# A change to a kernel

A Trainium2 kernel in raw Bass. Each change is traced through the code before it is run; then its result is given, and at the end why.

## The inputs

From the reference program:

~~~python
D_MODEL = 1024
BATCH = 1
SEQ = 512
DEPTH = 2
GRID_W = 64
CTX_LEN = 256
N_MIXERS = 2
N_ATTN_LAYERS = (DEPTH + 1) // 2
N_GLA_LAYERS = DEPTH // 2
ALPHA = (2.0 * DEPTH) ** 0.25
BETA = (8.0 * DEPTH) ** -0.25
LN_EPS = 1e-5
DIFF_HEADS = 8
DIFF_HEAD_DIM = D_MODEL // DIFF_HEADS // 2
Q_BLOCK = 128
ROPE_BASE = 10000.0
ROT_FREQS = DIFF_HEAD_DIM // 4
GLA_HEADS = 4
GLA_DK = D_MODEL // 2 // GLA_HEADS
GLA_DV = D_MODEL // GLA_HEADS
GLA_GATE_RANK = 16
GLA_TAU = 16.0
GLA_CHUNK = 64
N_EXPERTS = 16
N_GROUPS = 4
EXPERTS_PER_GROUP = N_EXPERTS // N_GROUPS
TOP_K = 2
D_EXPERT = D_MODEL // 2
MOE_BLOCK = 128
kernel_name = 'hybrid_diffattn_gla_grouped_moe_prefix'
_drawn_inputs = setup_inputs
def setup_inputs(seed: int = 0) -> dict:
    key = jax.random.key(seed)
    ks = jax.random.split(key, 24)
    def nrm(k, shape, scale):
        return jax.random.normal(k, shape, jnp.float32) * scale
    dk_tot = GLA_HEADS * GLA_DK
    dv_tot = GLA_HEADS * GLA_DV
    return {
        'x': nrm(ks[0], (BATCH, SEQ, D_MODEL), 1.0),
        'c': nrm(ks[1], (BATCH, D_MODEL), 1.0),
        'ctx': nrm(ks[2], (BATCH, CTX_LEN, D_MODEL), 1.0),
        'c_ctx': nrm(ks[3], (D_MODEL,), 1.0),
        'ada_w': nrm(ks[4], (DEPTH, D_MODEL, 6 * D_MODEL), D_MODEL ** -0.5),
        'ada_b': nrm(ks[5], (DEPTH, 6 * D_MODEL), 0.02),
        'ln_g': 1.0 + nrm(ks[6], (DEPTH, 2, D_MODEL), 0.02),
        'ln_b': nrm(ks[7], (DEPTH, 2, D_MODEL), 0.02),
        'attn_w_qkv': nrm(ks[8], (N_ATTN_LAYERS, D_MODEL, 3 * D_MODEL), D_MODEL ** -0.5),
        'attn_w_o': nrm(ks[9], (N_ATTN_LAYERS, D_MODEL, D_MODEL), BETA * D_MODEL ** -0.5),
        'attn_lambda': nrm(ks[10], (N_ATTN_LAYERS, 4, DIFF_HEAD_DIM), 0.1),
        'attn_subln_g': 1.0 + nrm(ks[11], (N_ATTN_LAYERS, 2 * DIFF_HEAD_DIM), 0.02),
        'gla_w_in': nrm(ks[12], (N_GLA_LAYERS, D_MODEL, 2 * dk_tot + 2 * dv_tot), D_MODEL ** -0.5),
        'gla_wg_down': nrm(ks[13], (N_GLA_LAYERS, 2, D_MODEL, GLA_GATE_RANK), D_MODEL ** -0.5),
        'gla_wg_up': nrm(ks[14], (N_GLA_LAYERS, 2, GLA_GATE_RANK, dk_tot), GLA_GATE_RANK ** -0.5),
        'gla_bg': nrm(ks[15], (N_GLA_LAYERS, 2, dk_tot), 0.1),
        'gla_norm_g': 1.0 + nrm(ks[16], (N_GLA_LAYERS, GLA_DV), 0.02),
        'gla_w_o': nrm(ks[17], (N_GLA_LAYERS, dv_tot, D_MODEL), BETA * dv_tot ** -0.5),
        'router_w': nrm(ks[18], (D_MODEL, N_EXPERTS), D_MODEL ** -0.5),
        'router_b': nrm(ks[19], (N_EXPERTS,), 0.01),
        'moe_w_gate': nrm(ks[20], (DEPTH, N_EXPERTS, D_MODEL, D_EXPERT), D_MODEL ** -0.5),
        'moe_w_up': nrm(ks[21], (DEPTH, N_EXPERTS, D_MODEL, D_EXPERT), D_MODEL ** -0.5),
        'moe_w_down': nrm(ks[22], (DEPTH, N_EXPERTS, D_EXPERT, D_MODEL), BETA * D_EXPERT ** -0.5),
    }
def setup_inputs(seed=0):
    import zlib
    import numpy as np
    out = dict(_drawn_inputs(seed))
    spreads = {}
    factors = {'attn_subln_g': 4.037, 'gla_bg': 2.956, 'gla_norm_g': 5.367}
    for name, (base, spread) in spreads.items():
        noise = np.random.default_rng([zlib.crc32(name.encode()), seed]).standard_normal(out[name].shape)
        drawn = base * np.exp(spread * noise) if base else spread * noise
        out[name] = jnp.asarray(drawn.astype(out[name].dtype))
    for name, factor in factors.items():
        out[name] = (out[name] * factor).astype(out[name].dtype)
    return out
~~~

## The kernel

This version passes the check below. Parts that the changes do not touch are left out, as marked.

~~~python
from contextlib import ExitStack
import math
import numpy as np
import concourse.bass as bass
from concourse import mybir
ALU = mybir.AluOpType
ACT = mybir.ActivationFunctionType
F32 = mybir.dt.float32
I32 = mybir.dt.int32
AX = mybir.AxisListType
P = 128
D = 1024
KC = D // P
SEQ, CTX = 512, 256
TOK = SEQ + CTX
LT, CT = SEQ // P, CTX // P
NT = LT + CT
ALPHA = 4.0 ** 0.25
EPS = 1e-5
HEADS, HD = 8, 64
# ... lines 21 to 29 left out
MAXB = [(TOK * 2 + NE * (P - 1)) // P, (SEQ * 2 + NE * (P - 1)) // P]
NBMAX = TOK // P
TILES = [NT, LT]
STREAM = [("ada", 0, j) for j in range(4)]
# ... lines 34 to 40 left out
GLA0 = len(STREAM)
# ... lines 42 to 65 left out
LAYER0_COUNTS = {
# ... lines 67 to 69 left out
    "turn_use": 12,
    "y_mm": 6,
# ... lines 72 to 77 stand in the diff
    "y_all": 1,
    "scat": 192,
    "slot_ld": 16,
    "mask": 1,
    "rank_mm": 1,
    "xfin": 6,
# ... lines 84 to 98 stand in the diff
def constants():
    ident = np.eye(P, dtype=np.float32)
# ... lines 101 to 130 left out
def build(nc, a, out, consts, dumps=None):
    dumps = dumps or {}
    stack = ExitStack()
    with stack:
        def sb(name, cols, dt=F32, parts=P):
            return stack.enter_context(nc.sbuf_tensor(name, [parts, cols], dt))
        def sem(name):
            return stack.enter_context(nc.semaphore(name))
        def dram(name, shape, dt=F32):
            return nc.dram_tensor(name, shape, dt, kind="Internal").ap()
        ring = sb("ring", RING * SLOT)
        A0, A1, A2, A3 = (sb(f"arena{i}", NT * D) for i in range(4))
# ... lines 143 to 149 stand in the diff
        rowc = cst[:, 4 * P:4 * P + 64]
        kmul, jrow, sgn, tidf = rowc[:, 0:NBMAX], rowc[:, 8:36], rowc[:, 40:56], rowc[:, 56:56 + NT]
        modd = dram("mod_rows", [2, 2, 6 * D])
        hfd = [dram(f"ffn_in{l}", [TILES[l] * P, D]) for l in range(2)]
        ypad = [dram(f"expert_out{l}", [(MAXB[l] + 2) * P, D]) for l in range(2)]
        tokd = [dram(f"slot_token{l}", [P * 28, 1], I32) for l in range(2)]
        xsave = dram("x_between_layers", [SEQ, D])
        cur = [0]
        def take(n):
            cur[0] += n
            return sm[:, cur[0] - n:cur[0]]
        c_raw, c_act = take(16), take(16)
        modc = [take(32) for _ in range(2)]
        st_a = [take(16) for _ in range(4)]
# ... lines 164 to 170 stand in the diff
        rb = take(16)
        bstot, etot = take(24), take(12)
# ... lines 173 to 182 left out
        zfill = idx32[:, 160:188]
# ... lines 184 to 186 left out
        ring_ld = [sem(f"ring_loaded{i}") for i in range(RING)]
        ring_used = sem("ring_used")
        const_ld, x_ld, silu_c = sem("const_loaded"), sem("x_loaded"), sem("silu_c_done")
# ... lines 190 to 214 stand in the diff
        xst = A1[:, :].rearrange("p (t n) -> p t n", t=NT)
        X = [A2[:, :].rearrange("p (t n) -> p t n", t=NT), A1[:, :].rearrange("p (t n) -> p t n", t=NT)]
        qT = A2[:, 0:4 * TOK].rearrange("p (h t) -> p h t", h=4)
        kT = A2[:, 4 * TOK:8 * TOK].rearrange("p (h t) -> p h t", h=4)
        vA = A3[:, 0:NT * 512].rearrange("p (t n) -> p t n", t=NT)
        PR = [A3[:, NT * 512 + i * 2 * TOK:NT * 512 + (i + 1) * 2 * TOK].rearrange("p (m k) -> p m k", m=2) for i in range(2)]
        qraw = [A3[:, NT * 512 + i * 512:NT * 512 + (i + 1) * 512] for i in range(2)]
        rtmp = A3[:, NT * 512 + 1024:NT * 512 + 1536]
        aT = [U[:, i * TOK:(i + 1) * TOK].rearrange("p (k q) -> p k q", k=NT) for i in range(2)]
        squares = U[:, 2 * TOK:2 * TOK + P]
        oall = A1[:, :].rearrange("p (t n) -> p t n", t=NT)
        adat = [A3[0:2, 4096 + i * 512:4096 + (i + 1) * 512] for i in range(2)]
        adab = [A3[0:2, 5120 + i * 512:5120 + (i + 1) * 512] for i in range(2)]
        oT = [A0[:, i * D:(i + 1) * D].rearrange("p (c t) -> p c t", c=KC) for i in range(2)]
        HF = [A0[:, (2 + i) * D:(3 + i) * D] for i in range(2)]
        scf, shf = A0[:, 4 * D:5 * D], A0[:, 5 * D:6 * D]
        gm, lng, lnb, Z = (A3[:, i * D:(i + 1) * D] for i in range(4))
        lamv = A3[:, 0:4 * HD]
        RT = A1[:, 4096:6144]
        xrow = A0[:, 0:D]
        xT = A0[:, D:2 * D].rearrange("p (c t) -> p c t", c=KC)
        gsil, gate = A0[:, 2 * D:2 * D + FE], A0[:, 2 * D + FE:3 * D]
        gT = A0[:, 3 * D:3 * D + FE].rearrange("p (c t) -> p c t", c=4)
        ysb = A0[:, 4 * D:5 * D]
# ... lines 239 to 245 stand in the diff
        R1 = A2[:, 0:LT * D].rearrange("p (t n) -> p t n", t=LT)
        QK = A3[:, 0:4096].rearrange("p (h k t) -> p h k t", h=GH, k=2)
# ... lines 248 to 250 left out
        W0, W1 = slot(GLA0 + 6), slot(GLA0 + 7)
# ... lines 252 to 291 left out
        def _(sp):
# ... lines 293 to 301 left out
            def store_row(n):
                _, l, j = STREAM[ADA_ITEMS[n]]
                sp.wait_ge(ada_row, n + 1)
                sp.dma_start(modd[l][:, j * 512:(j + 1) * 512], adat[n % 2]).then_inc(ada_st[n % 2], 16)
            def free(p):
                q = before(p)
                kind, l, j = STREAM[q]
                if kind == "moe":
                    if j % 3 == 0:
                        v = sp.value_load(inclI[0:1, j // 3:j // 3 + 1], min_val=1, max_val=64)
                        sp.wait_ge(L[l]["yd_mm"], v)
                elif kind == "gap":
                    sp.wait_ge(S["go_mm"], 16)
                elif kind == "wo":
                    last = turns(l).index(("o", TILES[l] - 1))
                    sp.wait_ge(L[l]["turn_use"], after(l, "turn_use", last + 1))
                else:
                    sp.wait_ge(ring_used, used_value(q))
# ... lines 320 to 324 left out
            def issue(p):
                if p >= RING:
                    free(p)
                sp.dma_start(slot(p), src_of(p) if STREAM[p][0] != "moe" else None).then_inc(ring_ld[SLOT_OF[p]], 16)
            def issue_expert(l, e_static, e):
# ... lines 330 to 333 left out
                for i, w in enumerate((uw, gw)):
                    src = w[:, bass.ds(e, 1), :].rearrange("p e n -> p (e n)")
                    sp.dma_start(slot(p + i), src).then_inc(ring_ld[SLOT_OF[p + i]], 16)
                src = dw[:, bass.ds(e, 1), :, :].rearrange("p e c n -> p (e c) n")
                sp.dma_start(slot(p + 2).rearrange("p (c n) -> p c n", c=4), src).then_inc(ring_ld[SLOT_OF[p + 2]], 16)
            load_bias(0)
            load_bias(1)
            for p in range(RING):
                issue(p)
                if p == 1:
                    for t in range(NT):
                        src = a["x"][0][t * P:(t + 1) * P, :] if t < LT else a["ctx"][0][(t - LT) * P:(t - LT + 1) * P, :]
                        sp.dma_start(xst[:, t, :], src).then_inc(x_ld, 16)
# ... lines 347 to 352 stand in the diff
                        sp.wait_ge(S["o_ev"], 48)
                        load_bias(4)
                        load_bias(5)
                    if p == GLA0:
                        sp.wait_ge(S["rope_done"], 16)
                        sp.dma_start(cs[:, :], consts[:, 4 * P + 64 + 2 * SEQ:NCONST]).then_inc(S["mask_ld"], 16)
# ... lines 359 to 362 left out
                sp.wait_ge(L[l]["tbl"], 1)
                with sp.Fori(1, NE // 2) as m:
                    for par in range(2):
                        v = sp.value_load(inclI[0:1, bass.ds(2 * m - 2 + par, 1)], min_val=1, max_val=64)
                        sp.wait_ge(L[l]["yd_mm"], v)
                        issue_expert(l, 2 + par, 2 * m + par)
        @block.tensor
        def _(pe):
# ... lines 371 to 383 left out
                mm.then_inc(ring_used, 1)
            def transpose_x(l):
# ... lines 386 to 405 stand in the diff
                if hg:
                    pe.wait_ge(S["o_ev"], NT * 4 * hg)
# ... lines 408 to 444 left out
                pe.wait_ge(S["v_mm"], NT * (hg + 1))
# ... lines 446 to 628 left out
            for n in range(18, 24):
                ada(n)
# ... lines 631 to 638 stand in the diff
                if h == 0:
                    ring_wait(p)
                w = slot(p).rearrange("p (c n) -> p c n", c=KC)
                if i >= 2:
                    pe.wait_ge(S["gq_ev"], i - 1)
                for c in range(KC):
                    mm = pe.matmul(bank[i % 2][:, :], w[:, c, h * P:(h + 1) * P], hT[:, c, 0:SEQ], start=(c == 0), stop=(c == KC - 1))
                mm.then_inc(S["gq_mm"], 1)
                if part:
                    if h >= 2:
                        pe.wait_ge(S["gk_ev"], h - 1)
# ... lines 650 to 652 left out
                    mm.then_inc(S["gk_mm"], 1)
                if h == 3:
                    pe.wait_ge(S["gq_mm"], i + 1)
                    if part:
                        pe.wait_ge(S["gk_mm"], 4)
                    pe.sem_inc(ring_used, 1)
            pe.wait_ge(S["gw_ld"], 64)
            pe.wait_ge(S["wz"], 2)
            pe.wait_ge(S["gq_ev"], 8)
# ... lines 662 to 665 left out
            mm.then_inc(S["gd_mm"], 1)
            pe.wait_ge(S["gd_ev"], 1)
            pe.wait_ge(S["gk_ev"], 4)
            def project(n):
# ... lines 670 to 674 left out
                if n >= 2:
                    pe.wait_ge(S["gv_ev"], n - 1)
                for c in range(KC):
                    mm = pe.matmul(bank[6 + n % 2][:, :], hT[:, c, t * P:(t + 1) * P], w[:, c, :], start=(c == 0), stop=(c == KC - 1))
                mm.then_inc(S["gv_mm"], 1)
                if n + 1 == len(vr_tiles) or vr_tiles[n + 1][0] != j:
                    pe.wait_ge(S["gv_mm"], n + 1)
# ... lines 682 to 753 left out
            for h in range(GH):
# ... lines 755 to 771 left out
                if h == 0:
                    pe.wait_ge(S["gv_ev"], len(vr_tiles))
# ... lines 774 to 783 left out
        def _(act):
            cnt = [0]
            def link(ins):
                cnt[0] += 1
                ins.then_inc(S["act"], 1)
                act.wait_ge(S["act"], cnt[0])
# ... lines 790 to 801 stand in the diff
            for hg in range(2):
                if hg:
                    act.wait_ge(S["o_mm"], NT * 4 * hg)
                for i in range(8 * hg, 8 * hg + 8):
# ... lines 806 to 810 left out
                    act.activation(qraw[i % 2], bank[i % 2][:, :], ACT.Copy).then_inc(S["qraw"], 1)
                    act.activation(dst[:, hb, SEQ:TOK], bank[2 + i % 2][:, 0:CTX], ACT.Copy).then_inc(S["ctx_ev"], 1)
                for t in range(NT):
                    act.wait_ge(S["v_mm"], NT * hg + t + 1)
                    act.activation(vA[:, t, :], bank[6 + t % 2][:, :], ACT.Copy).then_inc(S["v_ev"], 1)
                units = attn_units()
                scale = float(HD) ** -0.5
                def probs(k):
# ... lines 819 to 827 left out
                    if t < LT:
                        for m in range(2):
                            act.activation(PR[k % 2][:, m, 0:SEQ], (b0, b1)[m][:, :], ACT.Exp, bias=st[:, 4 + m:5 + m],
                                           scale=scale, accum_out=st[:, 6 + 2 * m:7 + 2 * m])
                    for m in range(2):
                        src = b2[:, m * CTX:(m + 1) * CTX] if t < LT else (b0, b1)[m][:, 0:CTX]
                        ins = act.activation(PR[k % 2][:, m, SEQ:TOK], src, ACT.Exp,
                                             bias=st[:, 4 + m:5 + m], scale=scale, accum_out=st[:, 7 + 2 * m:8 + 2 * m])
# ... lines 836 to 873 left out
            act.wait_ge(S["init"], 1)
            act.activation(rstd, ss, ACT.Sqrt, bias=epst, scale=1.0 / P).then_inc(S["rms_sqrt"], 1)
            def mixer_out(l):
                q = turns(l)
                for k in range(len(q)):
# ... lines 879 to 881 left out
                    act.activation(oT[k % 2][:, 0:4, :], bank[2][:, :].rearrange("p (c t) -> p c t", c=4), ACT.Copy)
                    act.activation(oT[k % 2][:, 4:8, :], bank[3][:, :].rearrange("p (c t) -> p c t", c=4), ACT.Copy
                                   ).then_inc(L[l]["turn_ev"], 1)
# ... lines 885 to 891 stand in the diff
            def moe(l):
                E = L[l]
                act.wait_ge(E["tbl"], 1)
                nb = act.value_load(inclI[0:1, NE - 1:NE], min_val=2, max_val=MAXB[l] + 1)
                def turned(j):
                    act.wait_ge(E["xt"], j + 1)
                    act.activation(xT[:, 4:8, :], bank[1][:, :].rearrange("p (c t) -> p c t", c=4), ACT.Copy).then_inc(E["xt_a"], 1)
                act.sem_inc(E["y_a"], 1)
                act.dma_start(ypad[l][(MAXB[l] + 1) * P:, :], X[l][:, 0, :]).then_inc(E["y_st"], 16)
                turned(0)
                with act.Fori(0, MAXB[l]) as j:
                    with act.If(j + 1 < nb):
# ... lines 904 to 909 left out
                        act.activation(ysb[:, 0:512], bank[5][:, :], ACT.Copy).then_inc(E["y_a"], 1)
                        act.wait_ge(E["y_a"], j + 2)
                        act.wait_ge(E["y_v"], j + 2)
                        act.dma_start(ypad[l][bass.ds(j * P, P), :], ysb).then_inc(E["y_st"], 16)
# ... lines 914 to 922 stand in the diff
            for i in range(8):
                part, h = divmod(i, 4)
                act.wait_ge(S["gq_mm"], i + 1)
                act.activation(QK[:, h, part, :], bank[i % 2][:, :], ACT.Copy, scale=(DK ** -0.5 if part == 0 else 1.0)
                               ).then_inc(S["gq_ev"], 1)
                if part:
                    act.wait_ge(S["gk_mm"], h + 1)
                    act.activation(KX[:, h, :], bank[2 + i % 2][:, 0:CTX], ACT.Copy).then_inc(S["gk_ev"], 1)
            act.wait_ge(S["gd_mm"], 1)
            act.activation(gdT[0:64, 0:SEQ], bank[0][0:64, :], ACT.Copy)
            act.activation(gdT[0:64, SEQ:TOK], bank[1][0:64, 0:CTX], ACT.Copy).then_inc(S["gd_ev"], 1)
            inv = 1.0 / TAU
            def project(n):
                j, t = vr_tiles[n]
                if j == 4 and t == 0:
                    act.wait_ge(S["xsave_st"], 16 * LT)
                act.wait_ge(S["gv_mm"], n + 1)
                dst = (V1 if j < 4 else R1)[:, t, (j % 2) * 512:(j % 2 + 1) * 512]
                act.activation(dst, bank[6 + n % 2][:, :], ACT.Copy if j < 4 else ACT.Silu).then_inc(S["gv_ev"], 1)
            def log_sigmoid(h, part):
# ... lines 943 to 950 left out
                else:
                    link(act.activation(LS[:, :, :], LS[:, :, :], ACT.Exp, scale=-1.0))
                    act.activation(LS[:, :, :], LS[:, :, :], ACT.Ln, bias=1.0).then_inc(S["ls_exp"], 1)
            def level(h, k):
                n = 7 * h + k
                act.wait_ge(S["lv_arg"], n + 1)
                act.activation(LVB[n % 3], LVB[n % 3], ACT.Exp, scale=inv).then_inc(S["lv_exp"], 1)
            bias = lambda n: bstot[:, n:n + 1]
            def decay_context(h):
# ... lines 960 to 964 left out
                act.activation(KXG[:, 1, :], bb[:, SEQ:TOK], ACT.Exp, scale=-inv, bias=bias(ctot[h % 2] + 1)).then_inc(S["kc_exp"], 1)
# ... lines 966 to 998 left out
            for h in range(GH):
                for k in range(8):
# ... lines 1001 to 1009 left out
                    if h == 0:
                        for n in range(VR_CUT[k], VR_CUT[k + 1]):
                            project(n)
                        if k == 7:
                            act.wait_ge(S["gv_mm"], len(vr_tiles))
# ... lines 1015 to 1037 left out
            act.wait_ge(S["gss"], 16)
            act.activation(rstd[:, 0:16], ss[:, 0:16], ACT.Sqrt, bias=epst, scale=1.0 / DV).then_inc(S["rms_sqrt"], 1)
# ... lines 1040 to 1042 left out
        def _(v):
            cnt = [0]
            def link(ins):
                cnt[0] += 1
                ins.then_inc(S["dve"], 1)
                v.wait_ge(S["dve"], cnt[0])
            def ada(n):
# ... lines 1050 to 1054 left out
                if n >= 2:
                    v.wait_ge(ada_st[n % 2], 16 * (n // 2))
# ... lines 1057 to 1068 stand in the diff
            v.wait_ge(S["lam_ld"], 16)
            v.wait_ge(ada_row, 4)
            lv4 = lamv.rearrange("p (k d) -> p k d", k=4)
            for i in range(2):
                ins = v.tensor_tensor_reduce(out=Z[:, i * HD:(i + 1) * HD], in0=lv4[:, 2 * i, :], in1=lv4[:, 2 * i + 1, :], scale=1.0, scalar=0.0,
# ... lines 1074 to 1076 left out
            link(v.tensor_tensor(nlam, lam4[:, 3:4], lam4[:, 2:3], ALU.subtract))
# ... lines 1078 to 1080 left out
            for hg in range(2):
# ... lines 1082 to 1090 left out
                scale = float(HD) ** -0.5
                def maxes(k):
# ... lines 1093 to 1108 left out
                    v.tensor_scalar(st[:, 4:6], peak, -scale, None, ALU.mult).then_inc(S["maxed"], 1)
# ... lines 1110 to 1143 left out
            def rms_rows(l, between=()):
# ... lines 1145 to 1151 left out
                for t in range(n):
                    o = src[:, t, :].rearrange("p (h w) -> p h w", h=nh)
                    r = rstd[:, t * nh:(t + 1) * nh].unsqueeze(2).to_broadcast([P, nh, w])
                    link(v.tensor_tensor(o, o, r, ALU.mult))
                    g = normg[l].unsqueeze(1).to_broadcast([P, nh, w])
                    if t == 0:
                        v.wait_ge(L[l]["rows_ld"], after(l, "rows_ld", 16))
# ... lines 1159 to 1173 stand in the diff
                    if t == 0:
                        v.wait_ge(S["xres_ld"], 16 * (NT + (LT if l else 0)))
                    v.wait_ge(L[l]["rows2_ld"], after(l, "rows2_ld", 48 if t < LT else 64))
                    for h in range(2):
                        ins = v.tensor_tensor(Z[:, h * 512:(h + 1) * 512], bank[4 * (t % 2) + h][:, :], gm[:, h * 512:(h + 1) * 512], ALU.mult)
                    ins.then_inc(L[l]["z_done"], 1)
# ... lines 1180 to 1186 stand in the diff
            def route(l, between=None):
                n = TILES[l]
# ... lines 1189 to 1199 left out
                def rank4(s, r, t, groups):
                    s, r, t = (x.rearrange("p (g i) -> p g i", i=4) for x in (s, r, t))
                    link(v.memset(r, 0.0))
                    for d in range(1, 4):
                        link(v.tensor_tensor(t[:, :, 0:4 - d], s[:, :, 0:4 - d], s[:, :, d:4], ALU.is_ge))
# ... lines 1205 to 1210 stand in the diff
                link(v.scalar_tensor_tensor(tmp, rk, 2.0, sel, ALU.is_lt, ALU.mult))
                link(v.tensor_reduce(gs, tmp.rearrange("p (g i) -> p g i", i=4), AX.X, ALU.add))
# ... lines 1213 to 1216 left out
                g4 = gt.unsqueeze(2).to_broadcast([P, 4 * n, 4])
# ... lines 1218 to 1237 left out
            def route_2(l):
# ... lines 1239 to 1288 left out
                v.tensor_copy(inclI, incl).then_inc(E["tbl"], 1)
            def moe(l):
                E = L[l]
                v.wait_ge(E["tbl"], 1)
# ... lines 1293 to 1310 left out
                        v.wait_ge(E["y_st"], 16 * (j + 1))
                        v.tensor_copy(ysb[:, 512:1024], bank[6][:, :]).then_inc(E["y_v"], 1)
# ... lines 1313 to 1330 stand in the diff
            ada(14)
            ada(15)
            route(0, between=16)
            ada(17)
            route_2(0)
            for n in range(18, 24):
# ... lines 1337 to 1343 stand in the diff
                v.wait_ge(S["ls_exp"], h + 1)
                bg = bgc[:, 4 * d + h:4 * d + h + 1]
                v.tensor_scalar(gb[:, d, 0:SEQ], bank[2 * d][:, :], bg, 0.0, ALU.add, ALU.min)
                link(v.tensor_scalar(gb[:, d, SEQ:TOK], bank[2 * d + 1][:, 0:CTX], bg, 0.0, ALU.add, ALU.min))
                link(v.tensor_tensor(LS[:, d, :], gb[:, d, :], LS[:, d, :], ALU.subtract))
                for o, w in [(b * P, P) for b in range(4)] + [(SEQ, CTX)]:
# ... lines 1350 to 1352 left out
                    one = ones[:, 0:1].to_broadcast([P, w])
# ... lines 1354 to 1415 left out
            for h in range(GH):
# ... lines 1417 to 1427 left out
                if h == 0:
                    v.wait_ge(S["gv_mm"], len(vr_tiles))
# ... lines 1430 to 1443 left out
        def _(g):
            cnt = [0]
            def link(ins):
                cnt[0] += 1
                ins.then_inc(S["pool"], 1)
                g.wait_ge(S["pool"], cnt[0])
# ... lines 1450 to 1464 stand in the diff
                hb, dst = i % 4, (qT, kT)[(i % 8) // 4]
                g.wait_ge(S["qraw"], i + 1)
# ... lines 1467 to 1469 left out
            def row(l, s, vec):
                return bcast_row(modd[l][s, vec * D:(vec + 1) * D], D)
            def mixer_rows(l):
# ... lines 1473 to 1475 left out
                g.dma_start(normg[l], gsrc.unsqueeze(0).to_broadcast([P, w])).then_inc(E["rows_ld"], 16)
                g.dma_start(rwt, a["router_w"].rearrange("(p c) e -> p c e", c=KC)).then_inc(S["routerw_ld"], 16)
                for t in range(TILES[l]):
                    src = xsave[t * P:(t + 1) * P, :] if l else (
                        a["x"][0][t * P:(t + 1) * P, :] if t < LT else a["ctx"][0][(t - LT) * P:(t - LT + 1) * P, :])
                    g.dma_start(X[l][:, t, :], src).then_inc(S["xres_ld"], 16)
# ... lines 1482 to 1484 left out
                g.dma_start(gm, row(l, 0, 2)).then_inc(E["rows2_ld"], 16)
                g.dma_start(lng, bcast_row(a["ln_g"][l, 0], D)).then_inc(E["rows2_ld"], 16)
                g.dma_start(lnb, bcast_row(a["ln_b"][l, 0], D)).then_inc(E["rows2_ld"], 16)
# ... lines 1488 to 1490 left out
                g.dma_start(scf, row(l, 0, 4)).then_inc(E["lgk"], 16)
                g.dma_start(shf, row(l, 0, 3)).then_inc(E["lgk"], 16)
# ... lines 1493 to 1509 stand in the diff
                    g.dma_start(hfd[l][t * P:(t + 1) * P, :], hf).then_inc(E[f"hf_st{t % 2}"], 16)
                    if l == 0 and t == LT - 1:
                        g.wait_ge(E["z_done"], after(l, "z_done", LT))
# ... lines 1513 to 1523 stand in the diff
                g.wait_ge(E["scat"], after(l, "scat", 32 * n))
                g.dma_start(slotI, tokd[l].rearrange("(p j) o -> p (j o)", j=28)).then_inc(E["slot_ld"], 16)
# ... lines 1526 to 1528 left out
            def moe(l):
                E = L[l]
                n = TILES[l]
                nb = g.value_load(inclI[0:1, NE - 1:NE], min_val=2, max_val=MAXB[l] + 1)
                def passed():
                    g.sem_inc(S["passed"], 1)
                def gather(j):
                    g.tensor_copy(idxcur, slotI[:, bass.ds(j, 1)]).then_inc(E["idx"], 1)
                    g.wait_ge(E["idx"], j + 1)
                    passed()
                    g.indirect_dma_start(out=xrow, out_offset=None, in_=hfd[l],
                                         in_offset=bass.IndirectOffsetOnAxis(ap=idxcur, axis=0)).then_inc(E["gath"], 16)
                g.tensor_copy(idxcur, slotI[:, 0:1]).then_inc(E["idx"], 1)
                g.wait_ge(E["idx"], 1)
                g.indirect_dma_start(out=xrow, out_offset=None, in_=hfd[l],
                                     in_offset=bass.IndirectOffsetOnAxis(ap=idxcur, axis=0)).then_inc(E["gath"], 16)
                with g.Fori(0, MAXB[l]) as j:
                    with g.If(j + 1 < nb):
                        g.wait_ge(E["xt"], j + 1)
                        g.wait_ge(E["gath"], 16 * (j + 1))
                        gather(j + 1)
                g.wait_ge(E["gath"], 16 * nb)
                passed()
                with g.Fori(0, MAXB[l] + 1) as j:
                    with g.If(j + 1 >= nb):
                        g.dma_start(ypad[l][bass.ds(j * P, P), :], X[l][:, 0, :]).then_inc(E["yfill"], 16)
# ... lines 1555 to 1558 left out
                g.dma_start(lng, bcast_row(a["ln_g"][l, 1], D)).then_inc(E["rows3_ld"], 16)
                g.dma_start(lnb, bcast_row(a["ln_b"][l, 1], D)).then_inc(E["rows3_ld"], 16)
                g.wait_ge(E["y_all"], after(l, "y_all", 1))
                fills = g.value_load(countI[0:1, 1:2], min_val=16, max_val=16 * 28)
                g.wait_ge(E["yfill"], fills)
# ... lines 1564 to 1584 stand in the diff
                    if l:
                        g.dma_start(out[0][t * P:(t + 1) * P, :], x).then_inc(S["outst"], 16)
                    elif t < LT:
                        g.dma_start(xsave[t * P:(t + 1) * P, :], x).then_inc(S["xsave_st"], 16)
# ... lines 1589 to 1595 left out
            g.sem_inc(S["wz"], 1)
# ... lines 1597 to 1599 left out
            for d in range(2):
                g.dma_start(bgc[:, 4 * d:4 * d + 4], a["gla_bg"][0, d].rearrange("(h p) -> p h", p=P), allow_slow_non_contiguous=True).then_inc(S["bg_ld"], 16)
            g.wait_ge(S["bg_ld"], 32)
            g.sem_inc(S["wz"], 1)
            for n in range(7 * GH):
# ... lines 1605 to 1619 left out
                g.tensor_tensor(kk[:, :, 1, :], rbk, b[:, :, 1, :], ALU.subtract).then_inc(S["lv_arg"], 1)
            g.wait_ge(S["go_mm"], 16)
            g.wait_ge(S["go_ev"], 16)
            g.wait_ge(S["gss"], 16)
# ... lines 1624 to 1626 left out
            g.wait_ge(S["outst"], 16 * LT)
# ... lines 1628 to 1646 left out
~~~

## The check

Each version is built for the chip and then run in the instruction-level simulator with its race detector on. The run must end, and the outputs must be finite and agree with the reference within bounds. A version can fail by a data race, a semaphore race, a deadlock, NaN or inf, wrong values, a read of memory that it has not written, or a refusal by the build. The simulator fills memory that was never written with NaN and refuses most reads of bytes that still belong to an earlier tile.

## Change 1, to the kernel above

~~~diff
--- before.py
+++ after.py
@@ -72,6 +72,7 @@
     "z_done": 6,
     "bn": 6,
     "ln_sqrt": 6,
+    "ln_r": 6,
     "ln_n": 6,
     "hf_rdy": 6,
     "aff": 1,
@@ -84,15 +85,18 @@
     "z2_done": 6,
     "bn2": 6,
     "ln2_sqrt": 6,
+    "ln2_r": 6,
     "ln2_n": 6,
+    "ya_scaled": 6,
     "rows_ld": 16,
     "rows2_ld": 64,
     "rows3_ld": 64,
     "lgk": 64,
     "hf_st0": 48,
     "hf_st1": 48,
-    "ya_ld0": 96,
-    "ya_ld1": 96,
+    "ya_ld0": 64,
+    "ya_ld1": 64,
+    "ya_ld2": 64,
 }
 def after(l, name, v):
     return v + (LAYER0_COUNTS[name] if l else 0)
@@ -143,7 +147,7 @@
         cst = sb("cst", 4 * P + 64)
         cs = sb("cos_sin_or_masks", 8 * P)
         U = sb("union_small", 1792)
-        sm = sb("small", 368)
+        sm = sb("small", 372)
         idx32 = sb("idx32", 192, I32)
         bank = [stack.enter_context(nc.psum_tensor(f"bank{i}", [P, 512], F32)) for i in range(8)]
         ident, rot, tri, ones = (cst[:, i * P:(i + 1) * P] for i in range(4))
@@ -164,7 +168,7 @@
         lam4, nlam = take(4), take(1)
         ss = take(48)
         rstd = take(48)
-        bst, mv, sd = take(12), take(2), take(2)
+        bst, mv, sd, nmu = take(12), take(2), take(2), take(2)
         W2 = take(12)
         bgc = take(8)
         epst = take(1)
@@ -190,25 +194,25 @@
         ada_row = sem("ada_row_ready")
         adab_ld = [sem(f"ada_bias_loaded{i}") for i in range(2)]
         ada_st = [sem(f"ada_row_stored{i}") for i in range(2)]
-        modc_ld = [sem(f"mod_cols_loaded{l}") for l in range(2)]
-        xt_mm = [sem(f"x_transposed{l}") for l in range(2)]
-        ht_l = [sem(f"h_latent_ready{l}") for l in range(2)]
-        ht_c = [sem(f"h_context_ready{l}") for l in range(2)]
+        modc_ld = sem("mod_cols_loaded")
+        xt_mm = sem("x_transposed")
+        ht_l = sem("h_latent_ready")
+        ht_c = sem("h_context_ready")
         S = {}
         for n in ("proj_mm", "qraw", "rot_mm", "rope_cos", "rope_done", "ctx_ev", "v_mm", "v_ev",
                   "sc_mm", "sc_half", "maxed", "exped", "pmix", "at_mm", "at_ev_lo", "at_ev_hi", "o_mm", "o_ev",
                   "lam_ld", "lam_a", "lam_b", "rms_sqrt", "dve", "act", "pool",
                   "cs_ld", "xres_ld", "routerw_ld",
-                  "gq_mm", "gq_ev", "gk_mm", "gk_ev", "gv_mm", "gv_ev", "gd_mm", "gd_ev", "gr_ev",
+                  "gq_mm", "gq_ev", "gk_mm", "gk_ev", "gv_mm", "gv_ev", "gd_mm", "gd_ev",
                   "gw_ld", "gu_mm", "ls_exp", "ls_done", "lv_arg", "lv_exp", "lv_mul", "lv_mm", "lv_ev",
                   "tl_exp", "tl_done", "kc_exp", "kc_done", "kc_mm", "kc_ev", "st_mm", "st_ev", "off_mm", "off_ev", "go_mm", "go_ev",
-                  "gss", "wz", "pool_ld", "passed", "bg_ld", "xsave_st", "mask_ld", "init", "outst"):
+                  "gss", "wz", "router_b_ld", "passed", "bg_ld", "xsave_st", "mask_ld", "init", "outst", "tok_zero"):
             S[n] = sem(n)
         L = [{n: sem(n) for n in LAYER0_COUNTS}]
         L.append(dict(L[0]))
         for l in range(2):
             L[l].update({n: sem(f"{n}{l}") for n in (
-                "tbl", "tok_zero", "idx", "gath",
+                "tbl", "idx", "gath",
                 "xt", "xt_a", "xt_v", "g_mm", "u_mm", "silu", "gmul", "gt_mm", "gt_ev", "yd_mm", "y_a", "y_v", "y_st", "yfill")})
         block = stack.enter_context(nc.Block())
         hT = A0[:, :].rearrange("p (c t) -> p c t", c=KC)
@@ -239,7 +243,7 @@
         gbank = [bank[2][:, 0:256], bank[7][:, 0:256]]
         gtbank = [bank[4][:, 0:256], bank[2][:, 256:512]]
         YB = [A1, A2]
-        yab = [[YB[l][:, (2 * i + k) * D:(2 * i + k + 1) * D] for i in range(2) for k in range(2)] for l in range(2)]
+        yab = [[YB[l][:, (2 * i + k) * D:(2 * i + k + 1) * D] for i in range(3) for k in range(2)] for l in range(2)]
         normg = [U[:, 256:256 + P], U[:, 256:256 + DV]]
         rwt = U[:, 0:128].rearrange("p (c n) -> p c n", c=KC)
         V1 = A1[:, :].rearrange("p (t n) -> p t n", t=NT)
@@ -347,6 +351,8 @@
                     sp.dma_start(cs[:, :], consts[:, 4 * P + 64:4 * P + 64 + 2 * SEQ]).then_inc(S["cs_ld"], 16)
             for l in range(2):
                 for p in range(RING if l == 0 else GLA0, MOEBASE[l]):
+                    if p == GLA0 + 3:
+                        sp.wait_ge(L[0]["z2_done"], NT - 2)
                     if STREAM[p][0] != "gap":
                         issue(p)
                     if p == ADA_ITEMS[4] + RING - 1:
@@ -386,20 +392,20 @@
                 nl = X[0] if l else xst
                 for c in range(KC):
                     if c >= 3:
-                        pe.wait_ge(ht_l[l], c - 2)
-                        pe.wait_ge(ht_c[l], c - 2)
+                        pe.wait_ge(ht_l, KC * l + c - 2)
+                        pe.wait_ge(ht_c, KC * l + c - 2)
                     for t in range(NT):
                         b = bank[c % 3] if t < LT else bank[3 + c % 3]
                         o = (t % LT) * P
                         mm = pe.transpose(b[:, o:o + P], nl[:, t, :].rearrange("p (q c) -> p c q", c=KC)[:, c, :], ident)
-                    mm.then_inc(xt_mm[l], 1)
+                    mm.then_inc(xt_mm, 1)
             pe.wait_ge(const_ld, 48)
             for n in range(4):
                 ada(n)
             pe.wait_ge(x_ld, 16 * NT)
             transpose_x(0)
-            pe.wait_ge(ht_l[0], KC)
-            pe.wait_ge(ht_c[0], KC)
+            pe.wait_ge(ht_l, KC)
+            pe.wait_ge(ht_c, KC)
             k_blk = 0
             for hg in range(2):
                 base = 4 + 3 * hg
@@ -631,8 +637,8 @@
             moe(0)
             pe.wait_ge(L[0]["xfin"], NT)
             transpose_x(1)
-            pe.wait_ge(ht_l[1], KC)
-            pe.wait_ge(ht_c[1], KC)
+            pe.wait_ge(ht_l, 2 * KC)
+            pe.wait_ge(ht_c, 2 * KC)
             for i in range(8):
                 part, h = divmod(i, 4)
                 p = GLA0 + part
@@ -790,12 +796,12 @@
             act.wait_ge(const_ld, 48)
             act.activation(c_act, c_raw, ACT.Silu).then_inc(silu_c, 1)
             def context_h(l):
-                act.wait_ge(modc_ld[l], 16 * 4)
+                act.wait_ge(modc_ld, 16 * 4 * (l + 1))
                 mvv = modc[l].rearrange("p (v s c) -> p v s c", v=2, s=2)
                 for c in range(KC):
-                    act.wait_ge(xt_mm[l], c + 1)
+                    act.wait_ge(xt_mm, KC * l + c + 1)
                     act.activation(hT[:, c, SEQ:TOK], bank[3 + c % 3][:, 0:CTX], ACT.Identity,
-                                   bias=mvv[:, 0, 1, c:c + 1], scale=mvv[:, 1, 1, c:c + 1]).then_inc(ht_c[l], 1)
+                                   bias=mvv[:, 0, 1, c:c + 1], scale=mvv[:, 1, 1, c:c + 1]).then_inc(ht_c, 1)
             act.wait_ge(S["lam_a"], 1)
             act.activation(lam4[:, 2:4], lam4[:, 0:2], ACT.Exp).then_inc(S["lam_b"], 1)
             context_h(0)
@@ -885,7 +891,12 @@
                     if k and q[k - 1][0] == "o":
                         t = q[k - 1][1]
                         act.wait_ge(L[l]["bn"], after(l, "bn", t + 1))
+                        if t:
+                            act.wait_ge(L[l]["ln_n"], after(l, "ln_n", t))
                         act.activation(sd[:, 0:1], mv[:, 1:2], ACT.Sqrt, bias=epst).then_inc(L[l]["ln_sqrt"], 1)
+                        act.wait_ge(L[l]["ln_r"], after(l, "ln_r", t + 1))
+                        x = X[l][:, t, :]
+                        act.activation(x, x, ACT.Identity, bias=nmu[:, 0:1], scale=sd[:, 0:1]).then_inc(L[l]["ln_n"], 1)
                 n = TILES[l]
                 act.wait_ge(L[l]["turn_use"], after(l, "turn_use", len(turns(l))))
                 act.activation(RT[:, 208:208 + n * 16], bank[6][:, 0:n * 16], ACT.Sigmoid).then_inc(L[l]["aff"], 1)
@@ -914,9 +925,24 @@
                 stores = act.value_load(countI[0:1, 0:1], min_val=16, max_val=16 * 28)
                 act.wait_ge(E["y_st"], stores)
                 act.sem_inc(E["y_all"], 1)
-                for t in range(TILES[l]):
+                n = TILES[l]
+                def scale(t):
+                    ya = yab[l][2 * (t % 3)]
+                    name = f"ya_ld{t % 3}"
+                    act.wait_ge(E[name], after(l, name, 32 * (t // 3 + 1)))
+                    act.activation(ya, ya, ACT.Copy, scale=W2[:, t:t + 1]).then_inc(E["ya_scaled"], 1)
+                scale(0)
+                scale(1)
+                for t in range(n):
                     act.wait_ge(E["bn2"], after(l, "bn2", t + 1))
+                    if t:
+                        act.wait_ge(E["ln2_n"], after(l, "ln2_n", t))
                     act.activation(sd[:, 1:2], mv[:, 1:2], ACT.Sqrt, bias=epst).then_inc(E["ln2_sqrt"], 1)
+                    act.wait_ge(E["ln2_r"], after(l, "ln2_r", t + 1))
+                    x = X[l][:, t, :]
+                    act.activation(x, x, ACT.Identity, bias=nmu[:, 1:2], scale=sd[:, 1:2]).then_inc(E["ln2_n"], 1)
+                    if t + 2 < n:
+                        scale(t + 2)
             mixer_out(0)
             moe(0)
             context_h(1)
@@ -1057,12 +1083,12 @@
                 one = 1.0 if j in (2, 3, 8, 9) else 0.0
                 v.scalar_tensor_tensor(adat[n % 2], bank[7][0:2, :], one, adab[n % 2], ALU.add, ALU.add).then_inc(ada_row, 1)
             def latent_h(l):
-                v.wait_ge(modc_ld[l], 16 * 4)
+                v.wait_ge(modc_ld, 16 * 4 * (l + 1))
                 mvv = modc[l].rearrange("p (v s c) -> p v s c", v=2, s=2)
                 for c in range(KC):
-                    v.wait_ge(xt_mm[l], c + 1)
+                    v.wait_ge(xt_mm, KC * l + c + 1)
                     v.tensor_scalar(hT[:, c, 0:SEQ], bank[c % 3][:, :], mvv[:, 1, 0, c:c + 1], mvv[:, 0, 0, c:c + 1],
-                                    ALU.mult, ALU.add).then_inc(ht_l[l], 1)
+                                    ALU.mult, ALU.add).then_inc(ht_l, 1)
             v.memset(epst, EPS).then_inc(S["init"], 1)
             for n in range(4):
                 ada(n)
@@ -1159,15 +1185,15 @@
                     v.tensor_tensor(o, o, g, ALU.mult).then_inc(L[l]["on_rdy"], 1)
                     if between and t % 2:
                         ada(between[t // 2])
-            def stats(l, t, x, name_bn, name_sqrt, name_n, col):
+            def stats(l, t, x, name_bn, name_sqrt, name_r, col):
                 link(v.bn_stats(bst[:, 0:6], x[:, 0:512]))
                 link(v.bn_stats(bst[:, 6:12], x[:, 512:1024]))
                 v.bn_aggr(mv, bst.rearrange("p (k s) -> p k s", k=2)).then_inc(L[l][name_bn], 1)
                 v.wait_ge(L[l][name_bn], after(l, name_bn, t + 1))
                 v.wait_ge(L[l][name_sqrt], after(l, name_sqrt, t + 1))
                 link(v.reciprocal(sd[:, col:col + 1], sd[:, col:col + 1]))
-                v.tensor_scalar(x, x, mv[:, 0:1], sd[:, col:col + 1], ALU.subtract, ALU.mult).then_inc(L[l][name_n], 1)
-                v.wait_ge(L[l][name_n], after(l, name_n, t + 1))
+                v.scalar_tensor_tensor(nmu[:, col:col + 1], mv[:, 0:1], -1.0, sd[:, col:col + 1], ALU.mult, ALU.mult
+                                       ).then_inc(L[l][name_r], 1)
             def mixer_norm(l):
                 for t in range(TILES[l]):
                     v.wait_ge(L[l]["y_mm"], after(l, "y_mm", t + 1))
@@ -1180,7 +1206,7 @@
                     v.wait_ge(L[l]["z_done"], after(l, "z_done", t + 1))
                     x = X[l][:, t, :]
                     link(v.scalar_tensor_tensor(x, x, ALPHA, Z, ALU.mult, ALU.add))
-                    stats(l, t, x, "bn", "ln_sqrt", "ln_n", 0)
+                    stats(l, t, x, "bn", "ln_sqrt", "ln_r", 0)
                     if l == 0:
                         for n in ADA_AFTER.get(("o", t), ()):
                             ada(n)
@@ -1205,6 +1231,7 @@
                         link(v.tensor_tensor(r[:, :, d:4], r[:, :, d:4], t[:, :, 0:4 - d], ALU.add))
                         link(v.scalar_tensor_tensor(r[:, :, 0:4 - d], r[:, :, 0:4 - d], 1.0, t[:, :, 0:4 - d], ALU.add, ALU.subtract))
                 v.wait_ge(E["aff"], after(l, "aff", 1))
+                v.wait_ge(S["router_b_ld"], 16)
                 a3 = aff.rearrange("p (t e) -> p t e", e=16)
                 link(v.tensor_tensor(sel.rearrange("p (t e) -> p t e", e=16), a3, rb.unsqueeze(1).to_broadcast([P, n, 16]), ALU.add))
                 rank4(sel, rk, tmp, 4 * n)
@@ -1313,18 +1340,17 @@
                 n = TILES[l]
                 for t in range(n):
                     x = X[l][:, t, :]
-                    ya, yb = yab[l][2 * (t % 2)], yab[l][2 * (t % 2) + 1]
-                    v.wait_ge(E[f"ya_ld{t % 2}"], after(l, f"ya_ld{t % 2}", 32 * (t // 2 + 1)))
+                    ya, yb = yab[l][2 * (t % 3)], yab[l][2 * (t % 3) + 1]
+                    v.wait_ge(E["ya_scaled"], after(l, "ya_scaled", t + 1))
                     if t == 0:
                         v.wait_ge(E["rows3_ld"], after(l, "rows3_ld", 48))
                     if t == LT:
                         v.wait_ge(E["rows3_ld"], after(l, "rows3_ld", 64))
-                    link(v.tensor_scalar(ya, ya, W2[:, t:t + 1], None, ALU.mult))
                     link(v.scalar_tensor_tensor(ya, yb, W2[:, n + t:n + t + 1], ya, ALU.mult, ALU.add))
                     v.tensor_tensor(ya, ya, gm, ALU.mult).then_inc(E["z2_done"], 1)
                     v.wait_ge(E["z2_done"], after(l, "z2_done", t + 1))
                     link(v.scalar_tensor_tensor(x, x, ALPHA, ya, ALU.mult, ALU.add))
-                    stats(l, t, x, "bn2", "ln2_sqrt", "ln2_n", 1)
+                    stats(l, t, x, "bn2", "ln2_sqrt", "ln2_r", 1)
             ada(4)
             rms_rows(0, between=(5, 6, 7))
             mixer_norm(0)
@@ -1337,7 +1363,7 @@
                 ada(n)
             moe(0)
             latent_h(1)
-            v.wait_ge(ht_l[1], KC)
+            v.wait_ge(ht_l, 2 * KC)
             v.wait_ge(S["mask_ld"], 16)
             def log_sigmoid(h, d):
                 gb = GB[h % 2]
@@ -1450,15 +1476,15 @@
             g.dma_start(lamv, a["attn_lambda"][0].rearrange("k d -> (k d)").unsqueeze(0).to_broadcast([P, 4 * HD])).then_inc(S["lam_ld"], 16)
             link(g.memset(idx32[:, :], 0))
             for l in range(2):
-                g.dma_start(tokd[l].rearrange("(p j) o -> p (j o)", j=28), zfill).then_inc(L[l]["tok_zero"], 16)
-            g.dma_start(rb, a["router_b"].unsqueeze(0).to_broadcast([P, 16])).then_inc(S["pool_ld"], 16)
+                g.dma_start(tokd[l].rearrange("(p j) o -> p (j o)", j=28), zfill).then_inc(S["tok_zero"], 16)
+            g.dma_start(rb, a["router_b"].unsqueeze(0).to_broadcast([P, 16])).then_inc(S["router_b_ld"], 16)
             def mod_cols(l, n):
                 for k in (n - 1, n):
                     g.wait_ge(ada_st[k % 2], 16 * (k // 2 + 1))
                 mvv = modc[l].rearrange("p (v s c) -> p v s c", v=2, s=2)
                 for vec in range(2):
                     for s in range(2):
-                        g.dma_start(mvv[:, vec, s, :], modd[l][s, vec * D:(vec + 1) * D].rearrange("(p c) -> p c", c=KC)).then_inc(modc_ld[l], 16)
+                        g.dma_start(mvv[:, vec, s, :], modd[l][s, vec * D:(vec + 1) * D].rearrange("(p c) -> p c", c=KC)).then_inc(modc_ld, 16)
             mod_cols(0, 3)
             g.wait_ge(S["cs_ld"], 16)
             for i in range(16):
@@ -1493,17 +1519,17 @@
                 for t in range(TILES[l]):
                     x = X[l][:, t, :]
                     hf = HF[t % 2]
-                    g.wait_ge(E["ln_n"], after(l, "ln_n", t + 1))
-                    if t == 0:
-                        g.wait_ge(E["rows2_ld"], after(l, "rows2_ld", 48))
-                        g.wait_ge(E["lgk"], after(l, "lgk", 32))
-                    if t == LT:
-                        g.wait_ge(E["lgk"], after(l, "lgk", 64))
-                    link(g.tensor_tensor(x, x, lng, ALU.mult))
-                    link(g.tensor_tensor(x, x, lnb, ALU.add))
                     if t >= 2:
                         g.wait_ge(E[f"hf_st{t % 2}"], after(l, f"hf_st{t % 2}", 16 * (t // 2)))
                         g.wait_ge(E["turn_mm"], after(l, "turn_mm", turns(l).index(("r", t - 2)) + 1))
+                    if t in (0, LT):
+                        if t == 0:
+                            g.wait_ge(E["rows2_ld"], after(l, "rows2_ld", 48))
+                        g.wait_ge(E["lgk"], after(l, "lgk", 32 if t == 0 else 64))
+                        link(g.tensor_tensor(hf, lnb, scf, ALU.mult))
+                        link(g.tensor_tensor(shf, shf, hf, ALU.add))
+                        link(g.tensor_tensor(scf, scf, lng, ALU.mult))
+                    g.wait_ge(E["ln_n"], after(l, "ln_n", t + 1))
                     link(g.tensor_tensor(hf, x, scf, ALU.mult))
                     g.tensor_tensor(hf, hf, shf, ALU.add).then_inc(E["hf_rdy"], 1)
                     g.wait_ge(E["hf_rdy"], after(l, "hf_rdy", t + 1))
@@ -1513,11 +1539,13 @@
                         g.dma_start(gm, row(l, 1, 2)).then_inc(E["rows2_ld"], 16)
                         g.dma_start(scf, row(l, 1, 4)).then_inc(E["lgk"], 16)
                         g.dma_start(shf, row(l, 1, 3)).then_inc(E["lgk"], 16)
+                    link(g.tensor_tensor(x, x, lng, ALU.mult))
+                    link(g.tensor_tensor(x, x, lnb, ALU.add))
             def dispatch(l):
                 E = L[l]
                 n = TILES[l]
                 g.wait_ge(E["tbl"], 1)
-                g.wait_ge(E["tok_zero"], 16)
+                g.wait_ge(S["tok_zero"], 32)
                 for k in range(2 * n):
                     g.indirect_dma_start(out=tokd[l], out_offset=bass.IndirectOffsetOnAxis(ap=addrI[:, k:k + 1], axis=0),
                                          in_=tidI[:, k % n:k % n + 1], in_offset=None).then_inc(E["scat"], 16)
@@ -1564,21 +1592,23 @@
                 passed()
                 def fetch(t):
                     for k in range(2):
-                        g.indirect_dma_start(out=yab[l][2 * (t % 2) + k], out_offset=None, in_=ypad[l],
+                        g.indirect_dma_start(out=yab[l][2 * (t % 3) + k], out_offset=None, in_=ypad[l],
                                              in_offset=bass.IndirectOffsetOnAxis(ap=destI[:, k * n + t:k * n + t + 1], axis=0)
-                                             ).then_inc(E[f"ya_ld{t % 2}"], 16)
+                                             ).then_inc(E[f"ya_ld{t % 3}"], 16)
                 fetch(0)
                 fetch(1)
+                fetch(2)
                 for t in range(n):
                     x = X[l][:, t, :]
                     if l == 0 and t == LT - 1:
                         g.wait_ge(E["z2_done"], after(l, "z2_done", LT))
                         g.dma_start(gm, row(l, 1, 5)).then_inc(E["rows3_ld"], 16)
+                    if t + 3 < n:
+                        g.wait_ge(E["z2_done"], after(l, "z2_done", t + 1))
+                        fetch(t + 3)
                     g.wait_ge(E["ln2_n"], after(l, "ln2_n", t + 1))
                     if t == 0:
                         g.wait_ge(E["rows3_ld"], after(l, "rows3_ld", 48))
-                    if t + 2 < n:
-                        fetch(t + 2)
                     link(g.tensor_tensor(x, x, lng, ALU.mult))
                     g.tensor_tensor(x, x, lnb, ALU.add).then_inc(E["xfin"], 1)
                     g.wait_ge(E["xfin"], after(l, "xfin", t + 1))
~~~

### Trace

1. Hunks in order.
   - `LAYER0_COUNTS`: adds `ln_r`, `ln2_r`, `ya_scaled` and `ya_ld2`; `ya_ld0/1` go from 96 to 64.
   - `small` grows from 368 to 372 columns; `nmu = take(2)` is new.
   - Semaphores: `modc_ld`, `xt_mm`, `ht_l`, `ht_c` and `tok_zero` become one each; `gr_ev` goes; `pool_ld` becomes `router_b_ld`.
   - `yab`: three pairs instead of two, in `A1` (layer 0) and `A2` (layer 1).
   - SP: a wait on `z2_done` at `GLA0 + 3`.
   - PE, ACT, DVE, Pool: waits on the merged semaphores get a layer offset.
   - ACT `mixer_out`: Identity normalises `x` using `sd` and `nmu`. ACT `moe`: `scale(t)` and the same Identity.
   - DVE `stats`: writes `nmu` instead of `x`. `route` waits on `router_b_ld`. Combine: the `W2` multiply moves to ACT.
   - Pool: `lng`/`lnb` are folded into `scf`/`shf`, with the affine on `x` after `hf`; `fetch(t + 3)` waits on `z2_done`.

2. Space and semaphore count. `take(2)` needs 2 columns and 4 are added. Visible bytes per partition: arenas 98304, `cst` 2304, `cs` 4096, `U` 7168, `sm` 1488, `idx32` 768, together 114128. `RING * SLOT` is left out, so the total cannot be formed; growth is 16 bytes before padding. Semaphores: five pairs merge (-5), `gr_ev` goes (-1), four are added, giving -2. Unseen uses of the old names, if any, are in left-out lines.

3. Merged semaphores: can layer 1 increments satisfy a layer 0 wait? Layer 0 of `modc_ld` needs 64 from four DMAs. Pool then runs its 16-step rope loop behind `qraw`, which needs projections behind `ht_l`/`ht_c` at 8, which need `modc_ld` at 64. The visible `mod_cols(0, 3)` precedes that loop; the layer 1 call is left out. For `xt_mm`, layer 1 waits for 9 to 16; for `ht_l`, PE at c=3 waits for 9 and at c=7 for 13. Each has one producing engine, so the counts line up. `tok_zero` waits for 32, the full sum of two DMAs, so no partial count can meet it.

4. SP wait `z2_done >= NT - 2` = 4. For l=0 the range ends at `MOEBASE[0]`; the hidden list decides, but the l=1 range starts at `GLA0`, so the wait belongs there. Tile 3 of layer 0's combine needs `ya_scaled`, itself fed by Pool gathers and ACT. No GLA weight takes part, hence no cycle.

5. Layer norm hand-off in the mixer. DVE: `bn_aggr` increments `bn`; ACT Sqrt increments `ln_sqrt`; DVE links the reciprocal, writes `nmu` = -mean·rstd and increments `ln_r`; ACT runs Identity with `scale=sd`, `bias=nmu`. This gives (x-mean)·rstd.
   - Reuse of `sd` at t=1: ACT waits `ln_n` 1 before Sqrt, so Identity of tile 0 has ended.
   - Reuse of `nmu` at t=1: DVE waits `ln_sqrt` 2, which follows that same wait. The last trip, t=5, waits 5 and behaves alike.
   - `mv` at t=1: overwritten after DVE passed `ln_sqrt` 1; Identity does not read it.
   - Operands: [P,1] fp32 scale and bias match the form in `context_h`.
   The combine uses column 1 in the same pattern through `ln2_n`, which ACT waits on before the next Sqrt.

6. Folding on Pool. hf = lnb·scf; shf += hf; scf *= lng; then hf = x·scf + shf. Expanded: (x·lng+lnb)·scf+shf, as before. At t=4, `hf_st0 >= 32` and the `turn_mm` wait now precede the scratch use of `HF[0]`. `scf`/`shf` for context are reloaded after `hf_rdy` 4, so tile 3's reads have ended, and `lgk >= 64` covers the new bytes. At t=0 `HF[0]` is written before `ln_n`; it shares `A0` with `hT`, as do `scf`/`shf`, whose earlier guard lies in left-out lines. The delayed affine on `x` is linked, so it completes before Pool reaches `dispatch` and the later gathers; ACT's fill read of tile 0 follows a `hf_rdy` of tile 1, through the router turns and `tbl`.

7. Gather counts. Tiles 0 and 3 use `ya_ld0` (32, 64), tiles 1 and 4 `ya_ld1`, tiles 2 and 5 `ya_ld2`; 64 each matches the table. Layer 1 begins at 64: tile 0 waits 96, tile 3 waits 128. `yab[0][4:6]` is `A1[4096:6144]`, the same bytes as `RT`; routing is finished before `tbl`, and gathers come later. The third pair fits: 6·1024 = 6144 columns.

8. Does any combine wait cycle? `scale(0)`, `scale(1)` feed DVE tiles 0 and 1. After Identity of tile 0 ACT runs `scale(2)`, whose gather was issued up front. `scale(3)` runs at t=1 and needs `fetch(3)`, issued by Pool at t=0 after `z2_done` 1, which needs only `ya_scaled` 1. No cycle.

9. Is the pair free when `fetch(t + 3)` is issued? Since (t+3) % 3 = t % 3, it writes the two buffers of tile t. Pool's lines are:
   `g.wait_ge(E["z2_done"], after(l, "z2_done", t + 1))`
   `fetch(t + 3)`
   DVE for tile t:
   `v.tensor_tensor(ya, ya, gm, ALU.mult).then_inc(E["z2_done"], 1)`
   `v.wait_ge(E["z2_done"], ...)`
   `link(v.scalar_tensor_tensor(x, x, ALPHA, ya, ALU.mult, ALU.add))`
   The last instruction reads `ya` after the increment that Pool waits on. Layer 0, t=0: `z2_done` becomes 1; DVE then begins to read `A1[:, 0:1024]` into `x`, while Pool passes its wait and gathers tile 3 into `yab[0][0]`, the same `A1[:, 0:1024]` (k=0 is first).

10. Does another wait order the two? Before that fetch at t=0 Pool has waited on `y_all`, `yfill` and `z2_done` 1; all precede the read. The wait that would imply it, `ln2_n` t+1 (behind `bn2`, which is behind the linked add), now stands after the fetch. At t=1 Pool has passed `ln2_n` 1, which speaks of tile 0, while `fetch(4)` overwrites tile 1's `ya`. At t=2 `fetch(5)` does the same to pair 2. In layer 1, t=0 repeats it in `A2[:, 0:1024]`. `yb` is safe, its read precedes the increment. The Trainium skill's architecture page says engines run in parallel and synchronise only through semaphores, so nothing else orders a Pool-issued DMA against a DVE read. The gather's latency may keep the numbers right, but it is no ordering.

11. `route` waits on `router_b_ld` 16, produced by the single `rb` DMA; this closes. ACT's `W2` read follows gathers issued after routing.

12. Weighing: the counts, the normalisation and the folded affine hold on the printed lines. The unordered write of `ya` against the residual add is present on every schedule, first in layer 0's combine at tile 0, and no earlier fault was found. The race detector is expected to report it there, even if the values would come out right.

Verdict before the run: it fails with a data race (chance of passing: 4 in 100).

### Result

The version failed with a data race.

~~~text
RaceCondition: Single-core race (core 0)
WRITE(arena1) without proper synchronization with prior op READ(arena1) which is DVE instruction #760, but this WRITE is only synchronized with DVE instructions through #759. The current op is SDMA packets on SWDGE queue 0 (qPoolDynamic) engines 0,1,2,3,4,5,6,7,8,9,10,11,12,13,14,15 (#81 on engine 0).
Prior Instruction I-6979 : DVE TensorScalarPtr wait:S[z2_done]>=1 out=[dt.float32@arena2_set:[[6144, 128], [1, 1024]]] in=[dt.float32@arena2_set:[[6144, 128], [1, 1024]], 1.4142135623730951, dt.float32@arena1_set:[[6144, 128], [1, 1024]]] op0=AluOpType.mult reverse0=False op1=AluOpType.add reverse1=False apply_transpose=False is_tensor_scalar_addr=False is_scalar_tensor_tensor=True is_tensor_tensor_scan=False negate_second_output=False  update:S[dve]++1
Current Instruction I-8158 :  PL DMACopy out=[dt.float32@arena1_set:[[6144, 128], [1, 1024]]] in=[dt.float32@expert_out0_set:[[1024, 3712], [1, 1024]], dt.int32@idx32_set+3:[[192, 128], [1, 1]], R[Pool_last_index_8156]] queue=qPoolDynamic mode=Copy oob_is_err=True cce_op=AluOpType.bypass single_packet=False ant_dge_precooked=False  update:S[ya_ld0]+=16
~~~

## Trying a fix

Steps 9 and 10 found this fault. DVE #760 is the residual add reading `arena1` columns 0 to 1023 after `z2_done` reaches 1; I-8158 is `fetch(3)` with k=0, updating `ya_ld0`, ordered only through #759. A repair needs a completion after that add: `bn2`, raised behind `link`, supplies it and keeps the fetch ahead of `ln2_n`.

~~~diff
--- before.py
+++ after.py
@@ -1605,5 +1605,5 @@
                         g.dma_start(gm, row(l, 1, 5)).then_inc(E["rows3_ld"], 16)
                     if t + 3 < n:
-                        g.wait_ge(E["z2_done"], after(l, "z2_done", t + 1))
+                        g.wait_ge(E["bn2"], after(l, "bn2", t + 1))
                         fetch(t + 3)
                     g.wait_ge(E["ln2_n"], after(l, "ln2_n", t + 1))
~~~

DVE waits for the linked residual add before `bn_stats` and `bn_aggr`, so `bn2` at t+1 covers the last reads of both buffers of tile t, in both layers. The count matches the table entry of 6. No cycle forms: `bn2` 1 needs only `scale(0)` and the first gathers. What remains is a fault hidden behind this stop, chiefly in layer 1. Chance of passing: 86 in 100.

The patched version passed the check.

The pass confirms that waiting on `bn2` cures the race; the patched version was not run on a chip. All three buffer pairs stay, and the fetch stays ahead of `ln2_n`, but it now also waits for the add and the tile's statistics, slightly more order than the add alone. The forecast's "`bn2` 1 needs only `scale(0)` and the first gathers" is false: at t = 0 DVE also waits for 48 on `rows3_ld`.

## Why change 1 failed

A refill must wait for a completion that follows another engine's last read of its buffer. The Trainium skill's architecture page supplies the ground: engines run in parallel and synchronise only through semaphores. Before the change, `fetch(t + 2)` stood behind the wait on `ln2_n`, which follows the residual add. A chip is exposed as well; whether the gather's start-up latency would hide the race there was not run.

The trace in hindsight. Steps 9 and 10 decided it, and they hold: one names the read and the gather that overwrites it, the other finds no wait between them.

Two phrases are false, without effect. Step 1 says "PE, ACT, DVE, Pool: waits on the merged semaphores get a layer offset". Pool's one printed wait of that kind is `g.wait_ge(S["tok_zero"], 32)`, the same 32 in both layers, as step 3 has it. Step 8 says that `z2_done` 1 "needs only `ya_scaled` 1", but at t = 0 DVE also waits for 48 on `rows3_ld`, fed by the first three of Pool's row loads. Two of these are printed, `lng` and `lnb`, and they stand before the fetches.

Steps 2, 3, 4 and 6 rest partly on left-out lines (ring size, the layer 1 `mod_cols` call, `STREAM`, the guard on `hT`). The pass of the patched version settles these doubts, those of order for the simulator only. The repeats at t = 1, t = 2 and in layer 1 were not reported separately.

To carry over. When a buffer refill is moved ahead of an older wait, list every read of the buffer and check that some wait before the refill, directly or through other waits, can be met only once that read has completed. An increment by an earlier instruction on the same buffer does not show this.
